# A change to a kernel

A Trainium2 kernel in raw Bass. Each change is traced through the code before it is run; then its result is given, and at the end why.

## The inputs

From the reference program:

~~~python
D_MODEL = 1024
BATCH = 1
SEQ = 256
DEPTH = 2
D_MIX = D_MODEL
HG_HEADS = 4
HG_DK = 64
HG_DV = 64
HG_QK = HG_HEADS * HG_DK
HG_W = HG_HEADS * HG_DV
GD_HEADS = 4
GD_DK = 128
GD_DV = 128
GD_QK = GD_HEADS * GD_DK
GD_W = GD_HEADS * GD_DV
RG_W = D_MIX - HG_W - GD_W
RG_BLOCKS = 4
RG_BD = RG_W // RG_BLOCKS
RG_C = 8.0
CONV_W = 4
D_FF = 2816
CHUNK = 64
EPS = 1e-6
SPLIT_SIZES = (HG_QK, HG_QK, HG_W, HG_W, GD_QK, GD_QK, GD_W, GD_W, GD_HEADS, GD_HEADS, RG_W, RG_W)
SPLIT_POINTS = tuple(int(p) for p in np.cumsum(SPLIT_SIZES)[:-1])
N_IN = int(sum(SPLIT_SIZES))
DEPTH_2 = 1
PLE_DIM = 256
RET_HEADS = 4
RET_QK_DIM = 256
RET_V_DIM = 512
RET_CHUNK = 128
RET_ROPE_BASE = 10000.0
DIL_GROUPS = ((128, 1), (512, 4), (2048, 16))
DIL_SLOTS = 8
DIL_HEAD_DIM = 64
DIL_BLOCK = 128
ROPE_THETA = 500000.0
ROPE_DIM = DIL_HEAD_DIM // 4
D_FF_2 = 4 * D_MODEL
RET_QK_W = RET_HEADS * RET_QK_DIM
RET_V_W = RET_HEADS * RET_V_DIM
DIL_HEADS = len(DIL_GROUPS) * DIL_SLOTS
def setup_inputs(seed=0):
    out = dict(first_inputs(seed))
    for name, value in second_inputs(seed + 1).items():
        if name != "x":
            out[name + "_2"] = value
    return out
def setup_inputs(seed=0):
    import zlib
    import numpy as np
    out = dict(_drawn_inputs(seed))
    spreads = {}
    factors = {'hg_norm_w': 4.696,
     'gd_norm_w': 3.373,
     'rg_br': 6.645,
     'rg_bi': 4.56,
     'norm_ffn2': 3.65,
     'b_gate_2': 8.0,
     'g_post_mix_2': 4.082,
     'g_pre_mlp_2': 12.963,
     'g_post_mlp_2': 19.656,
     'g_pre_ple_2': 33.549,
     'b_ple_gate_2': 64.0,
     'g_post_ple_2': 25.806}
    for name, (base, spread) in spreads.items():
        noise = np.random.default_rng([zlib.crc32(name.encode()), seed]).standard_normal(out[name].shape)
        drawn = base * np.exp(spread * noise) if base else spread * noise
        out[name] = jnp.asarray(drawn.astype(out[name].dtype))
    for name, factor in factors.items():
        out[name] = (out[name] * factor).astype(out[name].dtype)
    return out
~~~

## The kernel

This version passes the check below. Parts that the changes do not touch are left out, as marked.

~~~python
from contextlib import ExitStack
import numpy as np
import concourse.bass as bass
from concourse import mybir
ALU = mybir.AluOpType
ACT = mybir.ActivationFunctionType
AX = mybir.AxisListType
F32 = mybir.dt.float32
F32R = mybir.dt.float32r
I32 = mybir.dt.int32
P = 128
T = 256
# ... lines 13 to 18 left out
PANEL = KD * PC
# ... lines 20 to 29 left out
RAW_SLOTS, SPLIT_SLOTS, OP_SLOTS = 3, 2, 4
# ... lines 31 to 38 left out
NCOL = 0
# ... lines 40 to 92 left out
def build(nc, ap, out, stop_at=None):
    ctx = ExitStack()
    with ctx:
# ... lines 96 to 98 left out
        def sem(name):
            if name not in sems:
                sems[name] = ctx.enter_context(nc.semaphore(name))
            return sems[name]
        raw = sb("raw", [P, RAW_SLOTS, PANEL])
# ... lines 104 to 115 left out
        cols = sb("cols", [P, NCOL])
# ... lines 117 to 132 left out
        def c(name, i=0, n=1, rows=P):
            o = COL_AT[name] + i
            return cols[0:rows, o:o + n]
# ... lines 136 to 224 left out
        schedule, panels, ops = [], [], []
        bank_users = []
        n_col = n_act = n_dve = n_row = 0
        count = {"norm": 0, "fill": 0, "x": 0, "normed": 0, "group": 0, "turn": 0}
# ... lines 229 to 232 left out
        def panel(src, kt, ncols, kind, xop, ready, **more):
            nonlocal n_col, n_act, n_dve, n_row
            r = dict(p=len(panels), src=src, kt=kt, nc=ncols, kind=kind, xop=xop, ready=ready, **more)
            if kind != "row" and early[0]:
                n_scaled[0] += 1
                r.update(xop=g_op(early[1]["ops"]), ready=[], gained=count["fill"] if early[0] == EARLY else None, scaled=n_scaled[0],
                         norm=count["norm"], fill=early[1], half=EARLY - early[0])
# ... lines 240 to 255 left out
            panels.append(r)
            schedule.append(("panel", r))
            return r
        def wide(w, c0, ready, dst, between=None):
            nonlocal n_col, n_act
            for half in range(2):
                if half and between:
                    between()
                get = (lambda kk, half=half: u_op(4 * half + kk))
                r = dict(p=len(panels), src=w[:, 4 * half:4 * half + 4, c0:c0 + 2 * PC], kt=KD // 2, nc=2 * PC, kind="W",
                         xop=get, ready=ready, half=half, c=n_col, by="act", dst=dst)
                panels.append(r)
# ... lines 268 to 274 left out
        def resident(w, xop, ready, dst):
            nonlocal n_col, n_act
            r = dict(p=len(panels), src=kpn(w), kt=2, nc=D, kind="P", xop=xop, ready=ready, c=n_col, by="act", dst=dst,
# ... lines 278 to 283 left out
            panels.append(r)
            schedule.append(("panel", r))
            return r
        def step(name, **more):
            schedule.append((name, dict(panel=len(panels), nx=count["x"], op=len(ops), **more)))
        def g_op(n_ops):
            def get(kk):
                return tuple(gained_chunk(t, n_ops, kk // 2)[:, kk % 2, :] for t in (op_hi, op_lo))
            return get
        def u_op(kk):
            return u_hi[:, kk, :], u_lo[:, kk, :]
        def fill(**more):
            count["fill"] += 1
            early[0] = EARLY
            early[1] = dict(n=count["fill"], panel=len(panels), ops=len(ops), **more)
            return count["fill"]
        def norm_sum(src, next_="x_update", **more):
            count["norm"] += 1
            step("norm_sum", n=count["norm"], src=src, x=count["x"], group=count["group"], next=next_, fill=count["fill"], inside=0, c=n_col, **more)
            return count["norm"]
        def pre_norm(gain, at):
            step("gained", gain=gain, at=at, n=count["fill"] + 1)
            n = norm_sum("x", "fill", gain=gain, at=at)
            f = fill(norm=n, gain=gain, at=at)
            return f
        def x_update(kind, **more):
            count["x"] += 1
            step("x_update", kind=kind, group=count["group"], first=0, **more)
            if kind in ("half", "whole"):
# ... lines 313 to 320 left out
        def op_tiles(r):
            def get(kk):
                s = r["r"] % OP_SLOTS
                return op_hi[:, s, T * kk:T * kk + T], op_lo[:, s, T * kk:T * kk + T]
            return get
        def kpn(w):
            return w.rearrange("(k p) n -> p k n", p=P)
        def row_gemm_panel(w, i, r, first, last, base=None, woven=False, by_token=False):
            if r is not None:
                ready = [("op_ready", r["r"] + 1)]
                r["panel"] = len(panels)
                get = op_tiles(r)
            else:
                ready = base[0]
                get = (lambda kk, i=i: base[1](2 * i + kk))
            if first and acc_reader[0]:
                ready = ready + [acc_reader[0]]
            p = panel(kpn(w)[:, 2 * i:2 * i + 2, :], 2, D, "row", get, ready, first=first, last=last, woven=woven, by_token=by_token)
# ... lines 339 to 344 left out
        def ffn(layer, gain, gate, up, down):
# ... lines 346 to 370 left out
            x_update("half")
        def mixer(l):
# ... lines 373 to 418 left out
            for i in range(1, 7):
                step("gd_y", l=l, i=i)
                for half in range(2):
                    if n < 9 and (half == 0 or i <= 3):
                        step("hg_level", l=l, n=n, evac=e)
                        n += 1
                    if half == 0:
                        step("gd_z", l=l, i=i)
                    if n <= 9 and (half == 0 or i <= 3) and n + 2 < 8:
# ... lines 428 to 460 left out
        def second_block():
# ... lines 462 to 556 left out
            p_op["panel"] = len(panels)
# ... lines 558 to 563 left out
            for i in range(16):
# ... lines 565 to 573 left out
                r = operand(hid[:, len(ops) % 2, :], [("hid_ready", i + 1)] + [("panel_used", len(panels) + 1)] * (i == 0))
# ... lines 575 to 594 left out
        if stop_at in (None, "first", "mix2", "mlp2"):
            second_block()
        for i, (what, r) in enumerate(schedule):
            if what == "x_update":
                r["gained"] = next((w for w, _ in schedule[i + 1:] if w in ("gained", "norm_sum")), None) == "gained"
        n_inside, n_first, last_x, last_row = 0, 0, None, None
        for what, r in schedule:
            if what == "x_update":
                last_x = r
                if r["kind"] not in ("half", "whole") and r["gained"]:
                    n_first += 1
                    r["first"] = n_first
            if what == "norm_sum" and r["next"] == "fill" and r["n"] > 1:
                r["first"] = last_x["first"]
            if what == "panel" and r.get("gained") and r["norm"] > 1:
                r["by_chunk"] = True
                r["first_half"] = last_x["first"]
                if last_x["first"] and panels[r["p"] - 1]["kind"] != "P":
                    r["pair"] = panels[r["p"] + 1]
                    r["pair"]["paired"] = True
            if what == "norm_sum" and r["next"] == "x_update":
                n_inside += 1
                r["inside"] = n_inside
                if r["src"] != "gated":
                    last_row["sums"] = r
# ... lines 620 to 625 stand in the diff
            if b < 3:
                eng.wait_ge(sem(f"first_{part}"), 3 * p + b + 1)
            else:
                eng.wait_ge(sem(f"w_{part}_ready"), p + 1)
        def split_view(t, r):
            return t[:, r["p"] % SPLIT_SLOTS, 0:r["kt"] * r["nc"]]
        def col_bank(r):
            return bank[2] if r.get("in_dil") else colb[:, r["c"] % 3, :]
        def col_bank_free(eng, n):
            by, done = bank_users[n]
            eng.wait_ge(sem(f"{by}_evac"), done)
        def bank_done(eng, r, b):
            if b < 3:
                eng.wait_ge(sem("acc_bank"), 3 * (r["group"] - 1) + b + 1)
            else:
                eng.wait_ge(sem("panel_used"), r["panel"])
        def log1p(eng, link, o, e, s, q):
            link(eng.tensor_tensor(s, s, e, ALU.mult))
            link(eng.tensor_tensor(q, s, s, ALU.mult))
            link(eng.tensor_scalar(o, q, 2.0 / 17, 2.0 / 15, ALU.mult, ALU.add))
            for d in (13, 11, 9, 7, 5, 3, 1):
                link(eng.tensor_tensor(o, o, q, ALU.mult))
                link(eng.tensor_scalar(o, o, 2.0 / d, None, ALU.add))
            link(eng.tensor_tensor(o, o, s, ALU.mult))
        def angles(eng, link, ang, turns, o, part, shift_turns, shift):
            magic = 12582912.0
            tt, ts = eng.tensor_tensor, eng.tensor_scalar
            link(ts(turns, ang, 1.0 / (2 * np.pi), shift_turns, ALU.mult, ALU.add))
            link(ts(turns, turns, magic, None, ALU.add))
            link(ts(turns, turns, magic, None, ALU.subtract))
            c1, c2 = 6.28125, float(np.float32(2 * np.pi - 6.28125))
            c3 = float(2 * np.pi - 6.28125 - np.float64(np.float32(2 * np.pi - 6.28125)))
            link(ts(o, turns, -c1, None, ALU.mult))
            link(tt(o, o, ang, ALU.add))
            for c_ in (c2, c3):
                link(ts(part, turns, -c_, None, ALU.mult))
                link(tt(o, o, part, ALU.add))
            link(ts(o, o, shift, 3.1415925, ALU.add, ALU.min))
            return ts(o, o, -3.1415925, None, ALU.max)
# ... lines 665 to 689 stand in the diff
                    if p >= RAW_SLOTS:
                        sp.wait_ge(sem("w_hi_ready"), p - RAW_SLOTS + 1)
                        sp.wait_ge(sem("w_lo_ready"), p - RAW_SLOTS + 1)
                    dst = raw[:, p % RAW_SLOTS, 0:r["kt"] * r["nc"]].rearrange("p (k n) -> p k n", k=r["kt"])
                    sp.dma_start(dst, r["src"]).then_inc(sem(f"raw_loaded{p % RAW_SLOTS}"), 16)
            for b in range(4):
                sp.wait_ge(sem("x_updated"), 4 * (n_x - 1) + b + 1)
                sp.dma_start(out[:, 2 * b:2 * b + 2, :], x[:, 2 * b:2 * b + 2, :]).then_inc(sem("stored"), 16)
            sp.wait_ge(sem("stored"), 64)
        @block.gpsimd
        def _(pool):
            chain = [0]
            tt, ts = pool.tensor_tensor, pool.tensor_scalar
            def link(ins):
                chain[0] += 1
                ins.then_inc(sem("pool_chain"), 1)
                pool.wait_ge(sem("pool_chain"), chain[0])
            def rg_scan(r):
                l = r["l"]
                ra, rbx = rt, r_ig[:, 2:4, :]
                pool.wait_ge(sem("rg_tc"), l + 1)
                link(tt(rbx, rbx, xc, ALU.mult))
                pool.wait_ge(sem("rg_rcp"), l + 1)
                link(tt(rbx, rbx, rrcp, ALU.mult))
                link(ts(ra, rt, -1.0, 1.0, ALU.mult, ALU.add))
# ... lines 715 to 759 left out
            for b in range(4):
                pool.wait_ge(sem(f"x_loaded{b}"), 16)
# ... lines 762 to 767 left out
        def _(pe):
            def mm(o, a, b, start=True, stop=True):
                return pe.matmul(o, a, b, start=start, stop=stop, skip_group_check=True)
            def row_part(r, part):
                wh = split_view(w_hi, r).rearrange("p (k n) -> p k n", k=r["kt"])
                wl = split_view(w_lo, r).rearrange("p (k n) -> p k n", k=r["kt"])
                op_ready = dict(r["ready"]).get("op_ready")
                if part == 1:
                    pe.wait_ge(sem("w_lo_ready"), r["p"] + 1)
                if part == 2 and op_ready:
                    pe.wait_ge(sem("op_ready"), op_ready)
                for kk in range(r["kt"]):
                    xh, xl = r["xop"](kk)
                    for i in range(4 if r["by_token"] else 0):
                        last = mm(bank[i], (xh, xh, xl)[part][:, P * (i // 2):P * (i // 2) + P],
                                  (wh, wl, wh)[part][:, kk, 2 * T * (i % 2):2 * T * (i % 2) + 2 * T],
                                  r["first"] and part == 0 and kk == 0, False)
                    for m in range(0 if r["by_token"] else KD):
                        last = mm(acc[:, T * m:T * m + T], (wh, wl, wh)[part][:, kk, P * m:P * m + P], (xh, xh, xl)[part],
                                  r["first"] and part == 0 and kk == 0 and m % 2 == 0, False)
                return last
            def col_part(r, part, b, stop=False):
                w = split_view((w_hi, w_hi, w_lo)[part], r).rearrange("p (k n) -> p k n", k=r["kt"])
                u_ready = dict(r["ready"]).get("u_ready")
                if r["p"] < 2:
                    if part != 1:
# ... lines 794 to 800 stand in the diff
                if u_ready and part < 2:
                    pe.wait_ge(sem(("u_hi_ready", "u_ready")[part]), u_ready - 3 + b)
                for kk in (2 * b, 2 * b + 1):
                    if r.get("gained") and part == 0:
                        if kk == 0 and r.get("first_half"):
                            pe.wait_ge(sem("g_first"), r["first_half"])
                        elif kk == 1 or kk % 2 == 0:
                            pe.wait_ge(sem("g_hi_ready"), 4 * (r["gained"] - 1) + b + 1)
                    xh, xl = r["xop"](kk)
                    xo = (xh, xl, xh)[part]
                    for m in range(max(r["nc"] // P, 1)):
                        o, m_ = col_bank(r)[:, T * m:T * m + T], slice(P * m, P * m + P)
                        pair = (w[:, kk, m_], xo) if r["kind"] == "A" else (xo[:, m_], w[:, kk, :])
                        last = mm(o, *pair, part == 0 and kk == 0 and m == 0, stop and kk == 2 * b + 1)
                return last
            def strips(o, n, b):
                pe.wait_ge(sem("sq_ready"), 4 * (n - 1) + b + 1)
                for kk in (2 * b, 2 * b + 1):
                    g = slice(32 * (kk % 4), 32 * (kk % 4) + 32)
                    last = mm(o[g, :], ones[:, 0:32], sq[:, kk, :], kk < 4, kk >= 2)
                return last
            def first_strips(b):
                pe.wait_ge(sem("sq_ready"), b + 1)
                for kk in (2 * b, 2 * b + 1):
                    g = slice(32 * (kk % 4), 32 * (kk % 4) + 32)
                    last = mm(aux[g, 0:T], ones[:, 0:32], sq[:, kk, :], kk < 4, kk >= 4)
                return last
            def gemm(r):
                p = r["p"]
                if r.get("in_dil"):
# ... lines 831 to 836 left out
                op_ready = ready.get("op_ready")
# ... lines 838 to 874 left out
                                xh, xl = r["xop"](kk)
                                for part in range(3):
                                    last = mm(o[:, T * m:T * m + T], (wh, wh, wl)[part][:, kk, 2 * P * i + P * m:2 * P * i + P * m + P],
                                              (xh, xl, xh)[part], m == 0 and kk == 0 and part == 0, kk == 1 and part == 2)
                        if i < 3:
                            last.then_inc(sem("p_bank"), 1)
                elif r["kind"] == "W":
                    for ms in ((0, 1),) if r["half"] == 0 else ((0,), (1,)):
                        for part in range(3):
                            if part == 2:
                                pe.wait_ge(sem("w_lo_ready"), p + 1)
                            for m in ms:
                                if r["half"] == 0 and part == 0:
                                    col_bank_free(pe, r["c"] + m - 3)
                                o, m_ = colb[:, (r["c"] + m) % 3, :], slice(P * m, P * m + P)
                                for kk in range(r["kt"]):
                                    xh, xl = r["xop"](kk)
                                    last = mm(o, (xh, xl, xh)[part][:, m_], (wh, wh, wl)[part][:, kk, :],
                                              r["half"] == 0 and part == 0 and kk == 0,
                                              r["half"] == 1 and part == 2 and kk == r["kt"] - 1)
                        if ms == (0,):
                            last.then_inc(sem("wide_first"), 1)
                elif p < 2:
                    for b in range(4):
                        for part in ((0, 1, 2), (0, 2, 1))[p]:
# ... lines 900 to 905 stand in the diff
                            col_part(r, 0, b)
                            col_part(r, 2, b)
                            if r.get("pair"):
                                if b == 0:
                                    col_bank_free(pe, r["pair"]["c"] - 3)
                                    pe.wait_ge(sem("w_hi_ready"), p + 2)
                                col_part(r["pair"], 0, b)
                        order = (1,)
                    elif r.get("paired"):
                        order = (1, 2)
                    else:
                        order = (0, 2, 1) if r.get("gained") or r.get("fresh") else (0, 1, 2)
                    for part in order:
                        for b in range(r["kt"] // 2):
                            last = col_part(r, part, b, part == order[-1] and b == r["kt"] // 2 - 1)
                last.then_inc(sem("panel_used"), 1)
                if p == 0:
                    first_strips(3).then_inc(sem("norm_parts"), 1)
                elif r.get("gained"):
                    parts(r)
            def acc_turn(r):
                pe.wait_ge(sem("cst_loaded"), 16)
                pe.wait_ge(sem("acc_out_act"), 2 * r["n"])
                pe.wait_ge(sem("acc_out_dve"), 2 * r["n"])
                for m in range(KD):
# ... lines 931 to 933 left out
            def parts(r):
                pe.wait_ge(sem("sq_ready"), 4 * r["norm"])
                if panels[r["p"] - 1]["kind"] == "P":
                    pe.wait_ge(sem("act_evac"), panels[r["p"] - 1]["n"])
# ... lines 938 to 941 left out
            def parts_sum(r):
                pe.wait_ge(sem("parts_copied"), r["fill"]["n"])
                mm(aux[:, T:2 * T], ones, rstd[:, :]).then_inc(sem("norm_summed"), 1)
# ... lines 945 to 948 left out
            def tail_sums(r):
# ... lines 950 to 967 left out
                if r["src"] != "gated" and panels[r["panel"]]["kind"] != "P":
                    keep_warm(r["c"], 8)
            def norm_sum(r):
                if r["next"] == "fill":
# ... lines 972 to 1212 left out
            def dil(r):
                gate = panels[r["panel"]]
# ... lines 1215 to 1260 left out
                        gate_part(2 * (p - 2))
                    values(2 * p + 1)
            def dil_end(r):
                pe.wait_ge(sem("dil_o"), 2)
                for t in range(4):
                    for j in range(NT):
                        last = pe.transpose(acc[:, T * t + P * j:T * t + P * j + P], do[:, j, P * t:P * t + P], ident)
                last.then_inc(sem("dil_o_turned"), 1)
            run = {"panel": gemm, "gate_copies": gate_copies, "acc_turn": acc_turn, "norm_sum": norm_sum, "gd_ss": gd_ss, "rg_gates": rg_gates,
                   "spread": spread, "gd_scores": gd_scores, "gd_x0": gd_x0, "gd_y": gd_y, "gd_z": gd_z,
                   "hg_level": hg_level, "hg_out": hg_out, "gd_chunks": gd_chunks, "gd_norm": gd_norm, "ret_scores": ret_scores,
                   "ret_values": ret_values, "ret_norm": ret_norm, "dil_turn": dil_turn, "dil_first": dil_first, "dil": dil,
                   "dil_end": dil_end}
            pe.wait_ge(sem("ones_set"), 1)
            for i in range(16):
                mm(colb[:, 2, 0:P], ones, ones)
            for what, r in schedule:
                if what in run:
                    run[what](r)
        @block.scalar
        def _(act):
            chain = [0]
            def link(ins):
                chain[0] += 1
                ins.then_inc(sem("act_chain"), 1)
# ... lines 1286 to 1299 stand in the diff
                while n_hi[0] <= min(p, n_panels - 1):
                    split_hi(panels[n_hi[0]])
                    n_hi[0] += 1
            def act_t_free(n):
                if n >= 2:
                    name, v = ops[n - 2]["ready"][0]
                    act.wait_ge(sem(name), v)
            n_wide = [0]
            def wide_out(r):
                if r["half"] == 0:
                    return
                n_wide[0] += 1
                if r.get("tok", 0) >= 2:
                    act.wait_ge(sem("dil_turned"), 2 * r["tok"] - 2)
                for m in range(NT):
                    if m == 0:
                        act.wait_ge(sem("wide_first"), n_wide[0])
                    else:
                        act.wait_ge(sem("panel_used"), r["p"] + 1)
                    act.activation(r["dst"][:, m, :], colb[:, (r["c"] + m) % 3, :], ACT.Copy).then_inc(sem("act_evac"), 1)
            def panel(r):
                if r.get("sums"):
# ... lines 1322 to 1331 stand in the diff
                if r["kind"] == "P":
                    for i in range(3):
                        act.wait_ge(sem("p_bank"), i + 1)
                        act.activation(r["dst"][:, 2 * i:2 * i + 2, :].rearrange("p a b -> p (a b)"),
                                       colb[:, (r["c"] + i) % 3, :], ACT.Copy).then_inc(sem("act_evac"), 1)
                    return
                if r["kind"] == "row" or r["by"] != "act":
                    return
                if r.get("scaled"):
                    act.wait_ge(sem("scaled"), r["scaled"])
                else:
                    if r.get("split_first"):
                        split_hi_to(r["p"] + 2)
                    act.wait_ge(sem("panel_used"), r["p"] + 1)
                src = col_bank(r)
                src2 = src.rearrange("p (a b) -> p a b", b=T)
                what = r["evac"]
                if what[0] == "silu_h":
                    act_t_free(what[1])
                    ins = act.activation(act_t[:, what[1] % 2, :], src, ACT.Silu)
                elif what[0] == "relu":
                    act_t_free(what[1])
                    ins = act.activation(act_t[:, what[1] % 2, :], src, ACT.Relu)
                elif what[0] == "tap":
                    act.activation(what[1], src2, ACT.Copy)
                    for t in range(2):
                        ins = act.activation(what[2][:, t, :], src2[:, t, :], ACT.Copy, scale=c("gd_conv_w", what[3] + t))
                elif what[0] == "gate_bias":
                    if what[4] is not None and what[4] >= 2:
                        act.wait_ge(sem("ya_gated"), what[4] - 1)
                    for m in range(2):
                        dst = what[1] if len(what[1].shape) == 3 else what[1].rearrange("p (a b) -> p a b", b=T)
                        ins = act.activation(dst[:, m, :], src2[:, m, :], ACT.Sigmoid, bias=c(what[2], what[3] + m))
                        if m == 0 and r.get("ple") == 3:
# ... lines 1366 to 1370 left out
                if what[0] == "relu":
                    split_hi_to(r["p"] + 2)
            def resident_end(r):
                act.wait_ge(sem("panel_used"), r["p"] + 1)
                act.activation(r["dst"][:, 6:8, :].rearrange("p a b -> p (a b)"), aux[:, :], ACT.Copy).then_inc(sem("act_evac"), 1)
# ... lines 1376 to 1380 left out
            def norm_sum(r):
                def chunk(b):
                    if r["x"] == 0:
                        act.wait_ge(sem(f"x_loaded{b}"), 16)
                        act.wait_ge(sem("cols_loaded"), 16)
                    else:
                        act.wait_ge(sem("x_updated"), 4 * (r["x"] - 1) + b + 1)
                def high(b):
                    if b == 0 and r.get("first"):
# ... lines 1390 to 1394 left out
                    for t in range(2):
                        ins = act.activation(gained_chunk(op_hi, r["op"], b)[:, t, :], x[:, 2 * b + t, :], ACT.Copy,
                                             scale=c(r["gain"], r["at"] + 2 * b + t))
                        if b == 0 and t == 0 and r.get("first"):
# ... lines 1399 to 1413 left out
                if r["inside"]:
                    pair = r["src"] != "gated" and panels[r["panel"]].get("pair")
                    for b in range(4):
                        if b == 3 and pair and r["src"] == "x":
                            split_hi_to(r["panel"] + 1)
                        if r["src"] != "gated":
                            square(b)
                    if r["src"] == "gated":
                        for t in range(2):
                            act.wait_ge(sem("gated_half"), t + 1)
                            act.activation(sq[:, 6 + t, :], gate_t[:, 6 + t, :], ACT.Square)\
                                .then_inc(sem(("sq_half", "sq_ready")[t]), 1)
                        ln_exp_tables()
                    if pair and r["src"] == "acc":
                        split_hi_to(r["panel"] + 1)
                    act.wait_ge(sem("norm_summed"), r["n"])
                    rstd_from(rstd[:, :], aux[:, 0:T], 1.0 / D).then_inc(sem("rstd_ready"), 1)
                    return
                if r["next"] != "fill":
                    for b in range(4):
                        square(b)
                    ln_exp_tables()
                    act.wait_ge(sem("norm_summed"), r["n"])
                    rstd_from(rstd[:, :], aux[:, 0:T], 1.0 / D).then_inc(sem("rstd_ready"), 1)
                    return
                if r["n"] == 1:
                    ln_exp_tables()
# ... lines 1441 to 1448 stand in the diff
                        resident_end(panels[r["panel"] - 1])
                    square(0)
                    for b in (1, 2, 3):
                        high(b)
                    split_hi_to(r["panel"] + 1)
                    for b in (1, 2, 3):
                        square(b)
                    ln_exp_tables()
# ... lines 1457 to 1462 stand in the diff
                b = r["i"]
                act.wait_ge(sem("gated_ready"), b + 1)
                act.activation(sq[:, 2 * b:2 * b + 2, :], gate_t[:, 2 * b:2 * b + 2, :], ACT.Square).then_inc(sem("sq_ready"), 1)
            def fill(r):
                for i in range(4):
                    act.wait_ge(sem("u32_ready"), 4 * (r["n"] - 1) + i + 1)
                    act.activation(u_hi[:, 2 * i:2 * i + 2, :], u32[:, 2 * i:2 * i + 2, :], ACT.Copy)\
                        .then_inc(sem("u_hi_ready"), 1)
            def acc_out_(r):
                act.wait_ge(sem("panel_used"), r["panel"])
                for i in (0, 1):
                    act.activation(staged[:, i, :], bank[i], ACT.Copy).then_inc(sem("acc_out_act"), 1)
            def op_hi_(r):
                r = r["r"]
                for name, v in r["ready"]:
                    act.wait_ge(sem(name), v)
                if r["r"] >= OP_SLOTS:
                    act.wait_ge(sem("panel_used"), ops[r["r"] - OP_SLOTS]["panel"] + 1)
                src = r["src"]
                if isinstance(src, tuple):
                    src = u32[:, 2 * src[1]:2 * src[1] + 2, :].rearrange("p a b -> p (a b)")
                act.activation(op_hi[:, r["r"] % OP_SLOTS, :], src, ACT.Copy).then_inc(sem("op_hi_ready"), 1)
            def setup(r):
                act.wait_ge(sem("setup_a"), 1)
                act.activation(small[0:8, 34:36], c("a_log_rows", 0, 2, 8), ACT.Exp)
# ... lines 1488 to 1588 left out
            def hg_out(r):
# ... lines 1590 to 1597 left out
                for n in range(3):
                    act.wait_ge(sem("gd_turned"), 3 * l + n + 1)
                    dst = vtok[:, n, :] if n < 2 else ktok.rearrange("p a b -> p (a b)")
                    act.activation(dst, aux[:, :], ACT.Copy).then_inc(sem("gd_tok"), 1)
            def gd_chunks(r):
# ... lines 1603 to 1608 left out
                split_hi_to(r["panel"] + 1)
# ... lines 1610 to 1643 left out
            def dil_turn(r):
                i = r["i"]
                act.wait_ge(sem("dil_turned"), i + 1)
                dst = (qt if i < 6 else kt_)[:, 2 * (i % 6):2 * (i % 6) + 2, :]
                act.activation(dst, (aux[:, :], bank[0])[i % 2].rearrange("p (a b) -> p a b", b=T), ACT.Copy)\
# ... lines 1649 to 1662 left out
            def dil(r):
# ... lines 1664 to 1669 left out
                for p in range(DIL_S // 2):
# ... lines 1671 to 1673 left out
                    if p == 3:
                        split_hi_to(r["panel"] + 1)
# ... lines 1676 to 1682 left out
            for what, r in schedule:
                if what in AHEAD + ("gate_rows", "gd_conv", "rg_gates", "hg_log"):
                    split_hi_to(r["panel"] + 1)
# ... lines 1686 to 1688 left out
        def _(dve):
            chain = [0]
            def link(ins):
                chain[0] += 1
                ins.then_inc(sem("dve_chain"), 1)
                dve.wait_ge(sem("dve_chain"), chain[0])
            normed = [0]
            tt, ts, stt = dve.tensor_tensor, dve.tensor_scalar, dve.scalar_tensor_tensor
            def first_lo(p, b):
                first_ready(dve, "hi", p, b)
                tt(chunk_of(split_view(w_lo, panels[p]), b), chunk_of(raw[:, p, :], b),
                   chunk_of(split_view(w_hi, panels[p]), b).bitcast(F32), ALU.subtract)\
                    .then_inc(sem("first_lo" if b < 3 else "w_lo_ready"), 1)
            def split_lo(r):
                p = r["p"]
                if p == 1:
                    for b in range(4):
                        first_lo(1, b)
                    return
                dve.wait_ge(sem("w_hi_ready"), p + 1)
                tt(split_view(w_lo, r), raw[:, p % RAW_SLOTS, 0:r["kt"] * r["nc"]],
                   split_view(w_hi, r).bitcast(F32), ALU.subtract).then_inc(sem("w_lo_ready"), 1)
            n_lo = [1]
            def split_lo_to(p, gained_too=False):
                while n_lo[0] <= min(p, n_panels - 1) and (gained_too or not panels[n_lo[0]].get("gained")):
                    split_lo(panels[n_lo[0]])
                    n_lo[0] += 1
# ... lines 1716 to 1723 stand in the diff
                if r.get("scaled"):
                    dve.wait_ge(sem("rstd_ready"), r["norm"])
                if r.get("scaled") or r["by"] == "dve":
                    dve.wait_ge(sem("panel_used"), r["p"] + 1)
                if r.get("scaled"):
                    s = src[:, 0:T * max(r["nc"] // P, 1)].rearrange("p (a t) -> p a t", t=T)
                    tt(s, s, bc(rstd[:, :], 1, r["nc"] // P), ALU.mult).then_inc(sem("scaled"), 1)
                    split_lo_to(r["p"] + 2)
                if r["by"] != "dve":
                    return
                if r.get("scaled"):
                    dve.wait_ge(sem("scaled"), r["scaled"])
                what = r["evac"]
                if what[0] == "h":
                    n = what[1]
                    dve.wait_ge(sem("act_evac"), what[2])
                    if n >= 2:
                        dve.wait_ge(sem("op_hi_ready"), n - 1)
                        dve.wait_ge(sem("op_ready"), n - 1)
                    tt(hid[:, n % 2, :], act_t[:, n % 2, :], src, ALU.mult).then_inc(sem("dve_evac"), 1)
                else:
                    dve.tensor_copy(what[1], src[0:what[3], 0:T]).then_inc(sem("dve_evac"), 1)
                    dve.wait_ge(sem("dve_evac"), r["n"])
            def relu2(r):
# ... lines 1748 to 1752 left out
                split_lo_to(r["panel"] + 1)
            def op_lo_(r):
                r = r["r"]
                dve.wait_ge(sem("op_hi_ready"), r["r"] + 1)
                src = r["src"]
                if isinstance(src, tuple):
                    src = u32[:, 2 * src[1]:2 * src[1] + 2, :].rearrange("p a b -> p (a b)")
                s = r["r"] % OP_SLOTS
                tt(op_lo[:, s, :], src, op_hi[:, s, :].bitcast(F32), ALU.subtract).then_inc(sem("op_ready"), 1)
            def g_lo_(r, b):
                dve.wait_ge(sem("g_hi_ready"), 4 * (r["n"] - 1) + b + 1)
                hi, lo = gained_chunk(op_hi, r["op"], b), gained_chunk(op_lo, r["op"], b)
                for t in range(2):
                    ins = stt(lo[:, t, :], x[:, 2 * b + t, :], c(r["gain"], r["at"] + 2 * b + t), hi[:, t, :].bitcast(F32),
                              ALU.mult, ALU.subtract)
                ins.then_inc(sem("gained"), 1)
            def gained(r):
                for b in range(4):
                    if r["nx"] == 0:
                        dve.wait_ge(sem(f"x_loaded{b}"), 16)
                        g_lo_(r, b)
                        first_lo(0, b)
                    else:
                        update[0](b)
                    if b == 0 and r["nx"]:
                        split_lo_to(r["panel"], True)
# ... lines 1779 to 1791 stand in the diff
                    tt(u_lo[:, s, :], u32[:, s, :], u_hi[:, s, :].bitcast(F32), ALU.subtract).then_inc(sem("u_ready"), 1)
            def acc_out_(r):
                dve.wait_ge(sem("panel_used"), r["panel"])
                for i in (2, 3):
                    dve.tensor_copy(staged[:, i, :], bank[i]).then_inc(sem("acc_out_dve"), 1)
            update = [None]
            def strips_copied(r):
                dve.wait_ge(sem("sum_parts"), r["inside"])
                ts(rstd[:, :], colb[:, (r["c"] + 2) % 3, 0:T], 1.0 / 32, None, ALU.mult).then_inc(sem("sum_copied"), 1)
            sums = [None]
            def norm_sum(r):
                sums[0] = r
                if r["inside"] and r["src"] == "x":
                    strips_copied(r)
            def x_update(r):
                at = normed[0]
                def part(i0, n):
                    s = slice(i0, i0 + n)
                    if r["kind"] == "final":
                        for i in range(i0, i0 + n):
                            ins = stt(x[:, i, :], x[:, i, :], c("norm_final", i), rstd[:, :], ALU.mult, ALU.mult)
                        return ins
                    link(tt(u32[:, s, :], u32[:, s, :], bc(rstd[:, :], 1, n), ALU.mult))
                    return tt(x[:, s, :], x[:, s, :], u32[:, s, :], ALU.add)
                def chunk(b):
                    s = slice(2 * b, 2 * b + 2)
                    if r["kind"] in ("half", "whole"):
                        bank_done(dve, r, b)
                        ins = stt(x[:, s, :], bank[b].rearrange("p (a t) -> p a t", t=T),
                                  0.5 if r["kind"] == "half" else 1.0, x[:, s, :], ALU.mult, ALU.add)
# ... lines 1822 to 1831 left out
                if r["kind"] == "post":
                    normed[0] += 4
                    for b in range(4):
# ... lines 1835 to 1840 left out
                        if b == 0 and r["gained"] and panels[r["panel"] - 1]["kind"] != "P":
                            split_lo_to(r["panel"], True)
                if r["kind"] == "final" and r["gained"]:
                    split_lo_to(r["panel"], True)
# ... lines 1845 to 1849 left out
                if r["kind"] not in ("half", "whole"):
# ... lines 1851 to 1912 left out
            def conv(done, dst, src, w, taps, b=None):
                for n, tap in enumerate(taps):
                    for t in range(2):
                        if n or b is None:
                            if n:
                                dve.wait_ge(sem("dve_chain"), chain[0] - (n < len(taps) - 1 or t == 0))
                            ins = stt(dst[:, t, :], src[:, t, tap:tap + T], w(tap, t), dst[:, t, :], ALU.mult, ALU.add)
                        else:
                            ins = ts(dst[:, t, :], src[:, t, 0:T], w(0, t), b(t), ALU.mult, ALU.add)
# ... lines 1922 to 1954 left out
            def gd_scores(r):
# ... lines 1956 to 1961 left out
                for j in range(NT):
# ... lines 1963 to 1968 left out
                    for dst, src in ((c4[lo], (lo, slice(0, 4), lo)), (c4[hi], (hi, slice(0, 4), hi)), (o4[lo], (lo, slice(0, 4), hi))):
                        ins = stt(dst, l4[src], -1.0, rb[src], ALU.mult, ALU.mult)
# ... lines 1971 to 2046 left out
            def hg_out(r):
                l = r["l"]
                hg_collect(l, 8)
                split_lo_to(r["woven"]["p"] + 1)
# ... lines 2051 to 2144 left out
            def dil(r):
# ... lines 2146 to 2159 left out
                split_lo_to(r["panel"] + 1)
# ... lines 2161 to 2217 left out
            dve.wait_ge(sem("cols_loaded"), 16)
            for what, r in schedule:
                if what in AHEAD:
                    split_lo_to(r["panel"] + 1)
                if what in run:
                    run[what](r)
def kernel(**inputs):
# ... lines 2225 to 2228 left out
    def columns(a, n):
# ... lines 2230 to 2234 left out
    tab = {n: columns(i[n], 0) for n, _ in COLS if n in i and n not in ("hg_norm_w",)}
# ... lines 2236 to 2244 left out
    data = {
        "x_t": i["x"][0].T.reshape(KD, P, T).transpose(1, 0, 2),
        "p_t": i["p_2"][0, 0].T.reshape(2, P, T).transpose(1, 0, 2),
        "columns": np.concatenate([tab[n] for n, _ in COLS], 1), "constants": cst, "decay": decay,
# ... lines 2249 to 2262 left out
~~~

## The check

Each version is built for the chip and then run in the instruction-level simulator with its race detector on. The run must end, and the outputs must be finite and agree with the reference within bounds. A version can fail by a data race, a semaphore race, a deadlock, NaN or inf, wrong values, a read of memory that it has not written, or a refusal by the build. The simulator fills memory that was never written with NaN and refuses most reads of bytes that still belong to an earlier tile.

## Change 1, to the kernel above

~~~diff
--- before.py
+++ after.py
@@ -620,6 +620,7 @@
             if what == "panel" and r["kind"] == "row" and r["last"]:
                 last_row = r
         n_x, n_panels = count["x"], len(panels)
+        FIRST_RAW = [("raw_loaded0", 16), ("raw_loaded2", 16), ("x_loaded0", 32), ("x_loaded1", 32)]
         def chunk_of(v, b):
             return v[:, 2 * PC * b:2 * PC * b + 2 * PC]
         def first_ready(eng, part, p, b):
@@ -665,25 +666,26 @@
         block = ctx.enter_context(nc.Block())
         @block.sync
         def _(sp):
-            def load_chunk(p, b):
-                sp.wait_ge(sem(f"x_loaded{b}"), 16 * p + 16)
-                dst = chunk_of(raw[:, p, :], b).rearrange("p (k n) -> p k n", k=2)
-                sp.dma_start(dst, panels[p]["src"][:, 2 * b:2 * b + 2, :]).then_inc(sem(f"x_loaded{b}"), 16)
-            for b in range(3):
+            def load_x(b):
                 sp.dma_start(x[:, 2 * b:2 * b + 2, :], ap["x_t"][:, 2 * b:2 * b + 2, :]).then_inc(sem(f"x_loaded{b}"), 16)
-                if b == 0:
-                    sp.dma_start(cols[:, :], ap["columns"]).then_inc(sem("cols_loaded"), 16)
-            load_chunk(0, 0)
-            sp.dma_start(x[:, 6:8, :], ap["x_t"][:, 6:8, :]).then_inc(sem("x_loaded3"), 16)
+            def load_quarter(b):
+                dst = chunk_of(raw[:, 0, :], b).rearrange("p (k n) -> p k n", k=2)
+                if b >= 2:
+                    sp.wait_ge(sem(f"x_loaded{b - 2}"), 16)
+                sp.dma_start(dst, panels[0]["src"][:, 2 * b:2 * b + 2, :]).then_inc(sem(FIRST_RAW[b][0]), 16)
+            load_x(0)
+            sp.dma_start(cols[:, :], ap["columns"]).then_inc(sem("cols_loaded"), 16)
+            load_quarter(0)
             for b in range(1, 4):
-                load_chunk(0, b)
-            for b in range(4):
-                load_chunk(1, b)
+                load_x(b)
+                load_quarter(b)
             for what, r in schedule:
                 if what == "panel":
                     p = r["p"]
-                    if p < 2:
+                    if p == 0:
                         continue
+                    if p == 2:
+                        sp.wait_ge(sem("first_hi"), 2)
                     if p == RAW_SLOTS:
                         sp.dma_start(cst[:, :], ap["constants"]).then_inc(sem("cst_loaded"), 16)
                         sp.dma_start(rg_w[:, :], ap["rg_w"]).then_inc(sem("rg_w_loaded"), 16)
@@ -794,7 +796,7 @@
                         first_ready(pe, ("hi", "", "lo")[part], r["p"], b)
                 elif part == 2 and b == 0:
                     pe.wait_ge(sem("w_lo_ready"), r["p"] + 1)
-                if part == 1 and b == 1 and r.get("half") == 1:
+                if part == 1 and b == 1 and r.get("half") == 1 and r["p"] > 1:
                     parts_sum(r)
                 if r.get("gained") and part == 1:
                     pe.wait_ge(sem("gained"), 4 * (r["gained"] - 1) + b + 1)
@@ -900,6 +902,8 @@
                             last = col_part(r, part, b, b == 3)
                         if p == 0 and b < 3:
                             first_strips(b)
+                        if p == 1 and b == 0:
+                            parts_sum(r)
                 else:
                     if r.get("by_chunk"):
                         for b in range(4):
@@ -1286,14 +1290,15 @@
                 act.wait_ge(sem("act_chain"), chain[0])
             def split_hi(r):
                 p = r["p"]
-                act.wait_ge(sem(f"raw_loaded{p % RAW_SLOTS}"), 16 * (p // RAW_SLOTS + (p % RAW_SLOTS >= 2)))
+                act.wait_ge(sem(f"raw_loaded{p % RAW_SLOTS}"), 16 * (p // RAW_SLOTS + 1 + (p % RAW_SLOTS == 2)))
                 if p >= SPLIT_SLOTS:
                     act.wait_ge(sem("panel_used"), p - SPLIT_SLOTS + 1)
                 act.activation(split_view(w_hi, r), raw[:, p % RAW_SLOTS, 0:r["kt"] * r["nc"]], ACT.Copy)\
                     .then_inc(sem("w_hi_ready"), 1)
             n_hi = [2]
             def first_hi(p, b):
-                act.wait_ge(sem(f"x_loaded{b}"), 16 * p + 32)
+                name, v = FIRST_RAW[b] if p == 0 else ("raw_loaded1", 16)
+                act.wait_ge(sem(name), v)
                 act.activation(chunk_of(split_view(w_hi, panels[p]), b), chunk_of(raw[:, p, :], b), ACT.Copy)\
                     .then_inc(sem("first_hi" if b < 3 else "w_hi_ready"), 1)
             def split_hi_to(p):
@@ -1322,10 +1327,11 @@
                     ln_exp_tables()
                 split_hi_to(r["p"] + 1)
                 if r.get("scaled"):
-                    split_hi_to(r["p"] + 2)
+                    if r["p"]:
+                        split_hi_to(r["p"] + 2)
                     if r["half"] == 0:
                         fill(r["fill"])
-                        split_hi_to(r["p"] + 3)
+                        split_hi_to(r["p"] + (3 if r["p"] else 2))
                 if r["kind"] == "W":
                     wide_out(r)
                     return
@@ -1441,8 +1447,8 @@
                     for b in range(4):
                         high(b)
                         first_hi(0, b)
-                    for b in range(4):
-                        first_hi(1, b)
+                    first_hi(1, 0)
+                    first_hi(1, 1)
                 else:
                     high(0)
                     if panels[r["panel"] - 1]["kind"] == "P":
@@ -1457,6 +1463,9 @@
                     split_hi_to(r["panel"] + 2)
                 act.wait_ge(sem("norm_parts"), r["fill"] + 1)
                 act.activation(rstd[:, :], aux[:, 0:T], ACT.Copy).then_inc(sem("parts_copied"), 1)
+                if r["n"] == 1:
+                    first_hi(1, 2)
+                    first_hi(1, 3)
                 act.wait_ge(sem("norm_summed"), r["n"])
                 rstd_from(rstd[:, :], aux[:, T:2 * T], 1.0 / (32 * D)).then_inc(sem("rstd_ready"), 1)
             def ple_square(r):
@@ -1716,8 +1725,9 @@
             def panel(r):
                 split_lo_to(r["p"] - 1 if r.get("woven") else r["p"] if r.get("next_later") else r["p"] + 1)
                 if r.get("scaled") and r["half"] == 0:
-                    split_lo_to(r["p"] + 2)
-                    fill(r["fill"])
+                    if r["p"]:
+                        split_lo_to(r["p"] + 2)
+                    fill(r["fill"], r["p"] == 0)
                 if r["kind"] in ("row", "W", "P"):
                     return
                 src = colb[:, r["c"] % 3, :]
@@ -1779,13 +1789,15 @@
                 if r["nx"]:
                     for b in range(4):
                         g_lo_(r, b)
-            def fill(r):
+            def fill(r, split=False):
                 dve.wait_ge(sem("rstd_ready"), r["norm"])
                 dve.wait_ge(sem("panel_used"), r["panel"])
                 for i in range(4):
                     for kk in (2 * i, 2 * i + 1):
                         ins = stt(u32[:, kk, :], x[:, kk, :], c(r["gain"], r["at"] + kk), rstd[:, :], ALU.mult, ALU.mult)
                     ins.then_inc(sem("u32_ready"), 1)
+                if split:
+                    split_lo_to(2)
                 for i in range(4):
                     dve.wait_ge(sem("u_hi_ready"), 4 * (r["n"] - 1) + i + 1)
                     s = slice(2 * i, 2 * i + 2)
~~~

### Trace

1. Diff in order.
- FIRST_RAW names the semaphore and value for each quarter of panel 0: raw_loaded0/16, raw_loaded2/16, x_loaded0/32, x_loaded1/32.
- SP: x chunks alternate with panel 0 quarters. Panel 1 becomes one DMA on raw_loaded1. Panel 2's load waits `first_hi` >= 2.
- PE: `parts_sum` for panel 1 moves from part 1, b 1 to the end of b 0.
- ACT: `split_hi` counts change and `first_hi` takes new waits. Panel 0 skips the early split and splits to 2 after `fill`. `first_hi(1,2)` and `first_hi(1,3)` move behind `parts_copied`.
- DVE: the panel 2 low split moves inside `fill`, between the u32 and u_lo loops.

2. Do the raw_loaded counts match? `split_hi` waits 16*(p//3 + 1 + (p%3==2)).
- raw_loaded0: quarter 0 gives 16, panel 3 gives 32, panel 6 gives 48. Waits: p=3 is 32, p=6 is 48.
- raw_loaded1: panel 1 gives 16, panel 4 gives 32. Waits: 16 in `first_hi(1,b)`, then 32 for p=4.
- raw_loaded2: quarter 1 gives 16, panel 2 gives 32, panel 5 gives 48. Waits: p=2 is 16*(0+1+1)=32, p=5 is 16*3=48.
The last panels keep the same step of 16 per slot reuse, so every count agrees.

3. Can partial increments of two DMAs meet one wait? The Trainium skill's DMA page warns that two DMAs in flight on one semaphore can fill each other's count.
- raw_loaded2: panel 2 is issued after `sp.wait_ge(sem("first_hi"), 2)`. The second `first_hi` increment is attached to `first_hi(0,1)`, which itself waited raw_loaded2 >= 16. The first DMA has fully landed and its waiter has passed.
- raw_loaded0: panel 3 waits `w_hi_ready` >= 1, which `first_hi(0,3)` increments after ACT passed raw_loaded0 >= 16.
- raw_loaded1: panel 4 waits `w_hi_ready` >= 2, set by `first_hi(1,3)`, after all four waits on 16.
- x_loaded0 and x_loaded1: quarters 2 and 3 are issued behind `sp.wait_ge(sem(f"x_loaded{b - 2}"), 16)`, so the x DMA has landed first. ACT waits 32 for the quarter. The printed Pool, DVE and ACT waits for x are 16 and can only be met by the x DMA. x_loaded2 and x_loaded3 have one DMA each.
None of these semaphores has two DMAs in flight.

4. Raw bytes. Quarters use `chunk_of(raw[:, 0, :], b)`, elements 2*PC*b to 2*PC*b+2*PC, as before. Panel 1 goes through the general path: slot 1, k rows of nc columns, so row pair 2b, 2b+1 sits exactly in chunk b. `first_hi(1,b)` reads it after the full 16 of the whole DMA. DVE's `first_lo(1,b)` reads raw after `first_ready(dve, "hi", 1, b)`, hence after ACT, which came after the DMA. Panel 3's overwrite of slot 0 waits `w_hi_ready` and `w_lo_ready` >= 1, the last ACT and DVE readers on in-order queues. The removed `x_loaded` waits on SP guarded only the shared semaphore counts, and those counts are replaced.

5. Is ACT's new order free of a cycle? ACT for n=1: high(b) and first_hi(0,b) for four b, first_hi(1,0), first_hi(1,1), then wait `norm_parts` >= 1.
PE gives that after panel 0, which needs first_hi 1..3, w_hi_ready 1, first_lo 1..3, w_lo_ready 1, gained 1..4 and sq_ready. DVE's `gained` produces the lows per b from `g_hi_ready` and first_hi(0,b). None of these needs `first_hi(1,2)`. Who writes sq for the first norm is in lines left out; the change touches no square.

6. Could DVE reach `first_lo(1,2)` before finishing panel 0's lows, and so hold PE? `first_lo` is a counted semaphore with panel 0 at 1..3, and panel 1's waits are 4..6, so `gained` must precede `split_lo(1)` in the order already used. n_lo reaches panel 1 at a later AHEAD step or at panel 0. There DVE blocks at b=2 on first_hi >= 6, while ACT waits only for PE's panel 0, whose inputs are complete. No cycle there.

7. PE on panel 1, order (0,2,1). b=0 needs first_hi 4 and first_lo 4, both available without ACT passing `norm_parts`. Then `parts_sum` waits parts_copied >= 1. ACT increments it straight after reading aux and before first_hi(1,2). PE writes aux[:, T:2T] and increments norm_summed. b=2 and b=3 need first_hi 6 and w_hi_ready 2, which ACT issues next without needing PE. The moved call occurs once: col_part's call is shut off by `r["p"] > 1`.

8. PSUM around `parts_sum`. ACT's read of aux[:, 0:T] finishes before parts_copied, so there is no bank collision and rstd is complete for the matmul. The start flag clears has_written over the aux bank only; the strips there are already consumed by the ACT copy. Panel 1's open group is in a colb bank, and clearing reaches only the bank written, so its sum survives. rstd is overwritten by `rstd_from` after norm_summed, when PE has read it.

9. DVE and ACT around `fill`. DVE panel 0: `split_lo_to(1)`, wait rstd_ready 1, write u32 with u32_ready 1..4, then `split_lo_to(2)` waiting w_hi_ready 3. ACT panel 0: `split_hi_to(1)` does nothing because n_hi is 2; `fill` consumes u32_ready 1..4 and gives u_hi_ready 1..4; then `split_hi_to(2)` waits raw_loaded2 >= 32 and panel_used >= 1. SP released panel 2 at first_hi 2, and PE has finished panel 0. ACT then gives w_hi_ready 3, and DVE goes on to u_lo and `scaled` 1, for which ACT is waiting. Both orders are compatible: every u32 increment precedes the DVE wait.

10. Is w_lo slot 0 free when DVE splits panel 2? `split_hi(2)` waited panel_used >= 1, and DVE waits w_hi_ready 3 behind it, so PE's reads of panel 0 are done. Panel 3: ACT panel 1 runs `split_hi_to(3)`, waiting panel_used >= 2. PE finishes panel 1 with inputs already given, so dropping it from panel 0 starves nothing. DVE's `split_lo_to(3)` in panel 1 comes after `scaled` 2; ACT issues w_hi_ready 4 without waiting for `scaled` 2.

11. Arguments and operands. DVE `fill(r, split=False)` is called with two arguments and ACT keeps its own one-argument `fill`. Engines, dtypes and views are those already in use. Arithmetic and accumulation order within each colb group are unchanged, so values should not move.

12. Weighing: the riskiest new access is panel 2's DMA sharing raw_loaded2 with quarter 1; `sp.wait_ge(sem("first_hi"), 2)` closes it. The riskiest cycle is `first_hi(1,2)` behind `norm_parts`; PE gives `norm_parts` after panel 0, which does not need `first_hi(1,2)`, and that closes it. The left-out lines (AHEAD, Pool's opening) leave some doubt. The forecast is that it passes.

Verdict before the run: it passes the check (chance of passing: 88 in 100).

### Result

The version passed the check. It also gave the right result on a Trainium2 chip.

## Why change 1 passed

A near version failed with a semaphore race:

~~~text
SemaphoreRace: SP (I-64) increments semaphore 104:raw_loaded2 from 16 to 32 and is not ordered after Activation (I-15919)'s wait for it >= 16, which can be met by SP (I-56) (incremented it to 16) and also by this update: on hardware the wait may pass after either.
~~~

From that version to this one:

~~~diff
--- before.py
+++ after.py
@@ -685,4 +685,6 @@
                     if p == 0:
                         continue
+                    if p == 2:
+                        sp.wait_ge(sem("first_hi"), 2)
                     if p == RAW_SLOTS:
                         sp.dma_start(cst[:, :], ap["constants"]).then_inc(sem("cst_loaded"), 16)
~~~

The easiest place to break is `raw_loaded2`. `FIRST_RAW` makes it count quarter 1 of panel 0 to 16, and panel 2's load later raises it to 32. ACT waits for 16 in `first_hi(0, 1)`, and `split_hi` waits for 32 for panel 2.

Panel 2 goes to an unused raw slot, so `if p >= RAW_SLOTS` gives it no wait. In the near version the load could be in flight beside quarter 1. The message says just that: SP's increment from 16 to 32 is not ordered after an Activation wait for 16; in the printed code only `first_hi(0, 1)` makes that wait. The Trainium skill's page on DMA bandwidth and descriptors gives the chip's reason: engines finish independently, so two transfers sharing a semaphore can fill each other's count, and ACT could split a quarter that had not all landed.

The two lines that differ, `if p == 2:` and `sp.wait_ge(sem("first_hi"), 2)`, close this. The second increment of `first_hi` comes from the activation that follows ACT's wait for 16, so that wait has passed before panel 2 is issued. The other shared counts have their own order: `x_loaded0` and `x_loaded1` through `sp.wait_ge(sem(f"x_loaded{b - 2}"), 16)`, `raw_loaded0` and `raw_loaded1` through the `w_hi_ready` wait before panels 3 and 4.

The trace in hindsight. The forecast was right. Step 3 decided it: it tied `first_hi` at 2 to `first_hi(0,1)` and to that activation's wait for 16 on `raw_loaded2`. On a recount, the waits of 32 for panels 2, 3 and 4, 48 for 5 and 6, and the `first_hi` values 4 to 6 of panel 1 hold. Steps 5 and 12 left doubt over who writes `sq` for the first norm, `AHEAD` and Pool's opening, which are not fully printed; the pass shows that they hide no fault that the check finds.

To carry over. When a second DMA load is put on a semaphore that an earlier load already uses, and some wait takes the earlier load's count alone, check that its issue is ordered after that wait or after the earlier load's full increment, above all for the first load into a buffer slot, which no slot-reuse wait holds back.
